# Synchronisation between TensorE and VectorE in the level-by-level intra-chunk recurrence (level scores, key/query widening, running totals)

A Trainium2 kernel in raw Bass, reviewed for correctness before it was run.

## The reference

~~~python
import jax
import jax.numpy as jnp
from jax import lax
import numpy as np
D_MODEL = 1024
BATCH = 1
SEQ = 256
DEPTH = 2
GRID_W = 64
CTX_LEN = 256
CHUNK = 128
ROWS_PER_CHUNK = CHUNK // GRID_W
A_GROUPS = 4
A_DIM = 128
A_WIDTH = A_GROUPS * A_DIM
B_HEADS = 4
B_DIM = 128
B_WIDTH = B_HEADS * B_DIM
MIX_WIDTH = A_WIDTH + B_WIDTH
REC_HEADS = 8
REC_DK = 128
REC_DV = 128
REC_WIDTH = REC_HEADS * REC_DV
SCAN_CHUNK = 64
D_FF = 2816
N_EXPERTS = 8
TOP_K = 2
D_EXPERT = 3584
EPS = 1e-6
F_FLOOR = 1e-30
kernel_name = 'hybrid_fourier_gmlp_hgrn2_moe_dit'
def rmsnorm(x, gain):
    xf = x.astype(jnp.float32)
    y = xf * lax.rsqrt(jnp.mean(xf * xf, axis=-1, keepdims=True) + EPS)
    return (y * gain.astype(jnp.float32)).astype(x.dtype)
def ada_mod(cond, w, b):
    m = jax.nn.silu(cond) @ w + b
    return jnp.split(m[..., None, :], 6, axis=-1)
def modulate(h, shift, scale):
    return h * (1.0 + scale) + shift
def even_mixer(h, w_in, gmlp_w, gmlp_b, w_out, n_chunks):
    bsz, t, _ = h.shape
    p = h @ w_in
    a = p[..., :A_WIDTH].reshape(bsz, t, A_GROUPS, A_DIM)
    uv = jax.nn.gelu(p[..., A_WIDTH:], approximate=False).reshape(bsz, t, 2, B_HEADS, B_DIM)
    u, v = uv[:, :, 0], uv[:, :, 1]
    ya = jnp.real(jnp.fft.fft2(a.astype(jnp.float32), axes=(1, 3), norm='ortho'))
    vf = v.astype(jnp.float32)
    vn = (vf - jnp.mean(vf, axis=-1, keepdims=True)) * lax.rsqrt(jnp.var(vf, axis=-1, keepdims=True) + EPS)
    vn = vn.reshape(bsz, n_chunks, CHUNK, B_HEADS, B_DIM)
    z = jnp.einsum('hts,bnshc->bnthc', gmlp_w.astype(jnp.float32), vn) + gmlp_b.astype(jnp.float32).T[:, :, None]
    yb = u.astype(jnp.float32) * z.reshape(bsz, t, B_HEADS, B_DIM)
    y = jnp.concatenate([ya.reshape(bsz, t, A_WIDTH), yb.reshape(bsz, t, B_WIDTH)], axis=-1)
    return y.astype(h.dtype) @ w_out
def split_heads(a):
    return a.reshape(a.shape[0], a.shape[1], REC_HEADS, -1)
def hgrn_gates(z, lb):
    lb = lb.reshape(REC_HEADS, REC_DK)
    f = lb + (1.0 - lb) * jax.nn.sigmoid(z)
    log_f = jnp.log(jnp.maximum(f, F_FLOOR))
    k = (1.0 - lb) * jax.nn.sigmoid(-z)
    return k, log_f
def rec_query_gate(p):
    q = jax.nn.silu(split_heads(p[..., :REC_WIDTH].astype(jnp.float32))) * REC_DK ** -0.5
    g = p[..., REC_WIDTH:2 * REC_WIDTH]
    return q, g
def rec_state_inputs(p_state, lb_fwd, lb_bwd):
    zf, zb, i = [split_heads(a.astype(jnp.float32)) for a in jnp.split(p_state, 3, axis=-1)]
    return i, hgrn_gates(zf, lb_fwd), hgrn_gates(zb, lb_bwd)
def gla_scan(q, k, v, log_f, s0):
    bsz, t, nh, _ = q.shape
    nc = t // SCAN_CHUNK
    def chunks(a):
        return a.reshape(bsz, nc, SCAN_CHUNK, nh, a.shape[-1]).transpose(1, 0, 3, 2, 4)
    lower = jnp.tril(jnp.ones((SCAN_CHUNK, SCAN_CHUNK), dtype=bool))[:, :, None]
    def step(s, blk):
        qc, kc, vc, gc = blk
        b = jnp.cumsum(gc, axis=2)
        diff = b[:, :, :, None, :] - b[:, :, None, :, :]
        decay = jnp.where(lower, jnp.exp(jnp.where(lower, diff, 0.0)), 0.0)
        scores = jnp.einsum('bhtd,bhsd,bhtsd->bhts', qc, kc, decay)
        o = scores @ vc + jnp.einsum('bhtd,bhde->bhte', qc * jnp.exp(b), s)
        b_end = b[:, :, -1:, :]
        s_new = jnp.exp(b_end[:, :, 0, :, None]) * s + jnp.einsum('bhsd,bhse->bhde', kc * jnp.exp(b_end - b), vc)
        return s_new, o
    s_fin, o = lax.scan(step, s0, (chunks(q), chunks(k), chunks(v), chunks(log_f)))
    return o.transpose(1, 0, 3, 2, 4).reshape(bsz, t, nh, -1), s_fin
def gla_final_state(k, v, log_f):
    b = jnp.cumsum(log_f, axis=1)
    return jnp.einsum('bthd,bthe->bhde', k * jnp.exp(b[:, -1:] - b), v)
def flip(a):
    return jnp.flip(a, axis=1)
def bidir_scan(q, i, fwd, bwd, s_fwd, s_bwd):
    o_f, sf_out = gla_scan(q, fwd[0], i, fwd[1], s_fwd)
    o_b, sb_out = gla_scan(flip(q), flip(bwd[0]), flip(i), flip(bwd[1]), s_bwd)
    return o_f + flip(o_b), sf_out, sb_out
def rec_output(o, g, gain, w_out, dtype):
    bsz, t = o.shape[:2]
    y = rmsnorm(o, gain.reshape(REC_HEADS, REC_DV)) * jax.nn.silu(split_heads(g.astype(jnp.float32)))
    return y.reshape(bsz, t, REC_WIDTH).astype(dtype) @ w_out
def swiglu(h, w1, w3, w2):
    return (jax.nn.silu(h @ w1) * (h @ w3)) @ w2
def moe_swiglu(h, router_w, w1, w3, w2):
    logits = (h @ router_w).astype(jnp.float32)
    top_v, top_i = lax.top_k(logits, TOP_K)
    top_p = jax.nn.softmax(top_v, axis=-1)
    comb = jnp.sum(jax.nn.one_hot(top_i, N_EXPERTS, dtype=jnp.float32) * top_p[..., None], axis=-2).astype(h.dtype)
    y = jnp.zeros_like(h)
    for e in range(N_EXPERTS):
        y = y + comb[..., e:e + 1] * swiglu(h, w1[e], w3[e], w2[e])
    return y
def setup_inputs(seed: int = 0) -> dict:
    key = jax.random.key(seed)
    ks = jax.random.split(key, 24)
    n_even = (DEPTH + 1) // 2
    n_odd = DEPTH // 2
    def nrm(k, shape, scale):
        return jax.random.normal(k, shape, jnp.float32) * scale
    def gain(k, shape, noise=0.02):
        return 1.0 + nrm(k, shape, noise)
    return {
        'x': nrm(ks[0], (BATCH, SEQ, D_MODEL), 1.0),
        'c': nrm(ks[1], (BATCH, D_MODEL), 1.0),
        'ctx': nrm(ks[2], (BATCH, CTX_LEN, D_MODEL), 1.0),
        'c_ctx': nrm(ks[3], (D_MODEL,), 1.0),
        'w_ada': nrm(ks[4], (DEPTH, D_MODEL, 6 * D_MODEL), 0.5 * D_MODEL ** -0.5),
        'b_ada': nrm(ks[5], (DEPTH, 6 * D_MODEL), 0.02),
        'norm_mix': gain(ks[6], (DEPTH, D_MODEL)),
        'norm_ffn': gain(ks[7], (DEPTH, D_MODEL)),
        'norm_out': gain(ks[8], (D_MODEL,)),
        'w_in_even': nrm(ks[9], (n_even, D_MODEL, A_WIDTH + 2 * B_WIDTH), D_MODEL ** -0.5),
        'gmlp_w': nrm(ks[10], (n_even, B_HEADS, CHUNK, CHUNK), 0.5 * CHUNK ** -0.5),
        'gmlp_b': gain(ks[11], (n_even, B_HEADS, CHUNK)),
        'w_out_even': nrm(ks[12], (n_even, MIX_WIDTH, D_MODEL), MIX_WIDTH ** -0.5),
        'w_in_odd': nrm(ks[13], (n_odd, D_MODEL, 5 * REC_WIDTH), D_MODEL ** -0.5),
        'rec_lb': gain(ks[14], (n_odd, 2, REC_WIDTH), 0.1),
        'rec_norm': gain(ks[15], (n_odd, REC_WIDTH)),
        'w_out_odd': nrm(ks[16], (n_odd, REC_WIDTH, D_MODEL), REC_WIDTH ** -0.5),
        'ffn_w1': nrm(ks[17], (n_even, D_MODEL, D_FF), D_MODEL ** -0.5),
        'ffn_w3': nrm(ks[18], (n_even, D_MODEL, D_FF), D_MODEL ** -0.5),
        'ffn_w2': nrm(ks[19], (n_even, D_FF, D_MODEL), D_FF ** -0.5),
        'router_w': nrm(ks[20], (n_odd, D_MODEL, N_EXPERTS), D_MODEL ** -0.5),
        'moe_w1': nrm(ks[21], (n_odd, N_EXPERTS, D_MODEL, D_EXPERT), D_MODEL ** -0.5),
        'moe_w3': nrm(ks[22], (n_odd, N_EXPERTS, D_MODEL, D_EXPERT), D_MODEL ** -0.5),
        'moe_w2': nrm(ks[23], (n_odd, N_EXPERTS, D_EXPERT, D_MODEL), D_EXPERT ** -0.5),
    }
def reference(x, c, ctx, c_ctx, w_ada, b_ada, norm_mix, norm_ffn, norm_out,
              w_in_even, gmlp_w, gmlp_b, w_out_even,
              w_in_odd, rec_lb, rec_norm, w_out_odd,
              ffn_w1, ffn_w3, ffn_w2, router_w, moe_w1, moe_w3, moe_w2):
    bsz, n_lat, _ = x.shape
    rows = n_lat // GRID_W
    lat_chunks = rows // ROWS_PER_CHUNK
    ctx_chunks = ctx.shape[1] // CHUNK
    lb_soft = jax.nn.softmax(rec_lb.astype(jnp.float32), axis=0)
    lower_bounds = jnp.clip(jnp.cumsum(lb_soft, axis=0) - lb_soft[:1], 0.0, 1.0)
    zero_state = jnp.zeros((bsz, REC_HEADS, REC_DK, REC_DV), jnp.float32)
    xc = ctx
    for layer in range(DEPTH):
        last = layer == DEPTH - 1
        j = layer // 2
        sh_m, sc_m, g_m, sh_f, sc_f, g_f = ada_mod(c, w_ada[layer], b_ada[layer])
        sh_mc, sc_mc, g_mc, sh_fc, sc_fc, g_fc = ada_mod(c_ctx, w_ada[layer], b_ada[layer])
        h = modulate(rmsnorm(x, norm_mix[layer]), sh_m, sc_m)
        if layer % 2 == 0:
            y = even_mixer(h, w_in_even[j], gmlp_w[j], gmlp_b[j], w_out_even[j], lat_chunks)
            if not last:
                hc = modulate(rmsnorm(xc, norm_mix[layer]), sh_mc, sc_mc)
                xc = xc + g_mc * even_mixer(hc, w_in_even[j], gmlp_w[j], gmlp_b[j], w_out_even[j], ctx_chunks)
            x = x + g_m * y
        else:
            lb_f, lb_b = lower_bounds[j, 0], lower_bounds[j, 1]
            w_in = w_in_odd[j]
            hc = modulate(rmsnorm(xc, norm_mix[layer]), sh_mc, sc_mc)
            if last:
                ic, fwc, bwc = rec_state_inputs(hc @ w_in[:, 2 * REC_WIDTH:], lb_f, lb_b)
                s_f = gla_final_state(fwc[0], ic, fwc[1])
                s_b = gla_final_state(flip(bwc[0]), flip(ic), flip(bwc[1]))
            else:
                pc = hc @ w_in
                qc, gc = rec_query_gate(pc)
                ic, fwc, bwc = rec_state_inputs(pc[..., 2 * REC_WIDTH:], lb_f, lb_b)
                oc, s_f, s_b = bidir_scan(qc, ic, fwc, bwc, zero_state, zero_state)
                xc = xc + g_mc * rec_output(oc, gc, rec_norm[j], w_out_odd[j], xc.dtype)
            p = h @ w_in
            q, g = rec_query_gate(p)
            i, fw, bw = rec_state_inputs(p[..., 2 * REC_WIDTH:], lb_f, lb_b)
            o, _, _ = bidir_scan(q, i, fw, bw, s_f, s_b)
            x = x + g_m * rec_output(o, g, rec_norm[j], w_out_odd[j], x.dtype)
        hf = modulate(rmsnorm(x, norm_ffn[layer]), sh_f, sc_f)
        if layer % 2 == 0:
            x = x + g_f * swiglu(hf, ffn_w1[j], ffn_w3[j], ffn_w2[j])
            if not last:
                hfc = modulate(rmsnorm(xc, norm_ffn[layer]), sh_fc, sc_fc)
                xc = xc + g_fc * swiglu(hfc, ffn_w1[j], ffn_w3[j], ffn_w2[j])
        else:
            x = x + g_f * moe_swiglu(hf, router_w[j], moe_w1[j], moe_w3[j], moe_w2[j])
            if not last:
                hfc = modulate(rmsnorm(xc, norm_ffn[layer]), sh_fc, sc_fc)
                xc = xc + g_fc * moe_swiglu(hfc, router_w[j], moe_w1[j], moe_w3[j], moe_w2[j])
    return rmsnorm(x, norm_out)
_drawn_inputs = setup_inputs
def setup_inputs(seed=0):
    import zlib
    import numpy as np
    out = dict(_drawn_inputs(seed))
    spreads = {}
    factors = {'ctx': 8.0,
     'c_ctx': 8.0,
     'norm_mix': 6.547,
     'norm_ffn': 10.754,
     'norm_out': 9.193,
     'gmlp_b': 6.526,
     'rec_norm': 25.106}
    for name, (base, spread) in spreads.items():
        noise = np.random.default_rng([zlib.crc32(name.encode()), seed]).standard_normal(out[name].shape)
        drawn = base * np.exp(spread * noise) if base else spread * noise
        out[name] = jnp.asarray(drawn.astype(out[name].dtype))
    for name, factor in factors.items():
        out[name] = (out[name] * factor).astype(out[name].dtype)
    return out
~~~

## The kernel before

This version passed the check below.

Parts that the change does not touch are left out, as marked.

~~~python
from contextlib import ExitStack
import numpy as np
import concourse.bass as bass
from concourse import mybir
F32 = mybir.dt.float32
F32R = mybir.dt.float32r
U8 = mybir.dt.uint8
U32 = mybir.dt.uint32
I32 = mybir.dt.int32
ALU = mybir.AluOpType
ACT = mybir.ActivationFunctionType
AX = mybir.AxisListType
P = 128
D = 1024
KT = D // P
N_LAT = 256
N_CTX = 256
NT = N_LAT + N_CTX
TT = NT // P
LT = N_LAT // P
A_G = 4
B_H = 4
HEADS = 8
HG = 2
NG = HEADS // HG
G_UNITS = 10
OUT_SLOT = 4
R_W = HEADS * P
D_FF = 2816
N_EXP = 8
D_EXP = 3584
EPS = 1e-6
F_FLOOR = 1e-30
LN_NONE = -100.0
BANK = 512
UNIT = 1024
R = 6
LEAD = 5
FF_COLS = 256
FF_IT = D_FF // FF_COLS
FF_HALF = [(0, 6), (6, FF_IT - 6)]
CB = D_EXP // BANK
EXP_KT = D_EXP // P
UP_UNITS = CB * 8
EXP_UNITS = UP_UNITS + EXP_KT
U_IN_EVEN = 0
U_OUT_EVEN = U_IN_EVEN + 12
U_FFN = U_OUT_EVEN + 8
U_IN_ODD = U_FFN + FF_IT * 6
U_OUT_ODD = U_IN_ODD + 40
U_MOE = U_OUT_ODD + 8
C_ID, C_ONE, C_IOTA, C_TRI, C_SEL = 0, 128, 256, 384, 512
C_RES = 520
A_THIRDS = 6
A_COLS = 2048
A_SLOTS = 3
A_FFN = {}
# ... lines 58 to 60 left out
DFT_CS, DFT_CT, DFT_ST = 0, 256, 768
C_DFT = 1280
LEVELS = [1, 2, 4, 8, 16, 32, 64]
C_MASK = len(LEVELS) * P
V_C, V_CC, V_NMIX, V_NFFN, V_NOUT, V_LB, V_RNORM, V_ROWS = 0, 8, 16, 32, 48, 56, 72, 80
SH_M, SC_M, G_M, SH_F, SC_F, G_F = range(6)
ARENA = 14336
X_ROWS = 0
M_A, M_U, M_V, M_ACS, M_GW, M_DFT, M_TMP = 0, 2048, 4096, 6144, 10240, 10752, 12032
MASK_F = 4096
VEC_ROWS, B_ROWS = 12544, 12672
STATS = 13056
GB_ROW = 13312
ADA_ROW = 13824
A_SLOT_AT = [(4096, 9728), (6144, 8192), (6144, 8192), (8192, 10240), (8192, 10240), (8192, 10240)]
NORM_ORDER = [range(KT), (0, 1, 2, 3, 5, 6, 7, 4), (4, 5, 6, 7, 0, 1, 2, 3), range(KT)]
NORM_BANK = [3, 3, 4, 4, 3]
NORM_XC = [None, 0, 0, 4096]
RESID_AT = [0, 0, 16, 24, 32]
NORM_AT = [6144, 8192, 8192, 8192, 8192]
F_HID, F_SIL = 0, 6144
G_LAT = HG * N_LAT
R_KF, R_T, R_KB, R_LF, R_LB, R_V, R_Q, R_G = (G_LAT * k for k in (0, 2, 4, 6, 8, 10, 12, 13))
R_SET = 14 * G_LAT
X_ACC, X_HID, X_SIL, X_Y, X_OUT = 0, 2048, 2560, 3072, 4096
SLOTS = 128
HALF = SLOTS // 2
X_G, X_SPR, X_YS, X_HS, X_SS = 4096, 4608, 5120, 5632, 5888
M_RING = 14
M_SPACE = 6144
QUART = SLOTS // 4
KINDS = "MPSQS"
M_COL = {0: 0, 1: 2, 3: 1}
S_COL = {1: 4, 2: 3, 3: 6, 4: 5, 5: 7}
Q_TURN = KINDS.index("Q")
S_BANK = {"S": 0, "P": 7, "Q": 7}
CAPS = [SLOTS, SLOTS + QUART, SLOTS, HALF, HALF, HALF, QUART, HALF]
FIXED = len(KINDS)
M_TURNS = sum(k != "S" for k in KINDS)
S_TURNS = sum(k != "M" for k in KINDS)
N_OVER = 5
COL_OVER = N_EXP
NO_COL = N_EXP + N_OVER
T_LOOP, T_OVER, T_EXPERT = 0, 1, 2
LEVELS2 = 2 * N_EXP
W_KEY, W_SORT, W_ORD, W_CNT, W_CAP, W_SEL, W_PRE, W_PICK, W_OVER, W_TMP, W_LEFT, W_COMB = (
# ... lines 107 to 114 left out
def adds_before(tau):
    return sum(len(steps_of(k)) for k in KINDS[:tau])
def tally(n, per, k):
    if isinstance(n, tuple):
# ... lines 119 to 127 left out
UNITS = unit_order()
M_AT = {(tau, v): n for n, (tau, part, v) in enumerate(UNITS) if part != "s"}
S_AT = {(tau, v): n for n, (tau, part, v) in enumerate(UNITS) if part == "s"}
M_ORDER = [M_AT[tau, v] for tau in range(FIXED) if KINDS[tau] != "S" for v in range(EXP_UNITS)]
# ... lines 132 to 137 left out
def constants():
# ... lines 139 to 154 left out
    for tt in range(LT):
        d[:, DFT_CT + tt * N_LAT:DFT_CT + (tt + 1) * N_LAT] = np.cos(w[tt * P:(tt + 1) * P])
        d[:, DFT_ST + tt * N_LAT:DFT_ST + (tt + 1) * N_LAT] = -np.sin(w[tt * P:(tt + 1) * P])
    m = np.zeros((P, len(LEVELS), P), np.float32)
    for n, h in enumerate(LEVELS):
        block, side = i // (2 * h), i // h % 2
        m[:, n] = (block[:, None] == block[None, :]) & (side[:, None] != side[None, :])
    return c, m.reshape(P, -1)
def build(nc, x, c, ctx_in, c_ctx, w_ada, b_ada, norm_mix, norm_ffn, norm_out, w_in_even, gmlp_wt, gmlp_b,
# ... lines 164 to 166 left out
    with es:
        def sb(name, shape, dt=F32):
            return es.enter_context(nc.sbuf_tensor(name, shape, dt))
        def sem(name):
            return es.enter_context(nc.semaphore(name))
# ... lines 172 to 211 left out
        ps = es.enter_context(nc.psum_tensor("ps", [P, 8, BANK], F32))
# ... lines 213 to 256 left out
        dg_mm, dg_out, x_mm, x_cp = sem("dg_mm"), sem("dg_out"), sem("x_mm"), sem("x_cp")
        b_rdy, l_wide, l_upd, l_mm, l_cp = sem("b_rdy"), sem("l_wide"), sem("l_upd"), sem("l_mm"), sem("l_cp")
        i_mul, o_mm, o_sq, o_sum = sem("i_mul"), sem("o_mm"), sem("o_sq"), sem("o_sum")
        o_ln, o_std, r32_done, rhi_done, rlo_done = (sem("o_ln"), sem("o_std"), sem("r32_done"),
# ... lines 261 to 286 left out
        def moe_seen(n):
            k = n % M_RING
            earlier = len(range(k, U_MOE, R)) if k < R else 0
            return moe_in[k], 16 * (earlier + n // M_RING + 1)
        hidden_s = scratch[:, 0:EXP_KT * HALF]
# ... lines 292 to 322 left out
        def _(sp):
# ... lines 324 to 345 left out
            for row, n, v in ((V_C, 8, c[0]), (V_CC, 8, c_ctx), (V_NMIX, 16, norm_mix), (V_NFFN, 16, norm_ffn),
                              (V_NOUT, 8, norm_out), (V_LB, 16, rec_lb[0]), (V_RNORM, 8, rec_norm[0])):
                flat = v if len(v.shape) == 1 else v.rearrange("a b -> (a b)")
                sp.dma_start(vr[row:row + n, :], flat.rearrange("(r q) -> r q", q=P)).then_inc(vec_in, 16)
            sp.dma_start(ar(B_ROWS, P)[0:96, :], b_ada.rearrange("l (r q) -> (l r) q", q=P)).then_inc(vec_in, 16)
# ... lines 351 to 437 left out
            with sp.If(n_over):
                with sp.Fori(0, n_over) as j:
                    e = sp.value_load(trips[0:1, bass.ds(j + (T_EXPERT + COL_OVER), 1)], min_val=0, max_val=N_EXP - 1)
                    for v in range(EXP_UNITS):
                        sp.wait_ge(s_used, j * EXP_UNITS + (used + v))
                        moe_load(len(UNITS) + v, expert_unit(v, e))
                sp.nop()
            for t in range(LT):
# ... lines 446 to 449 left out
        def _(pe):
# ... lines 451 to 561 left out
                        m = pe.matmul(ps[:, g, s * 256:(s + 1) * 256], acs[:, tok, g, P:2 * P],
                                      ar(M_DFT + DFT_ST + t * N_LAT, N_LAT), start=False, stop=(t == LT - 1))
                m.then_inc(y_mm, 1)
            pe.wait_ge(dft_out, 8)
            pe.wait_ge(ln_done, 16)
            for h in range(B_H):
                for t in range(TT):
                    m = pe.matmul(ps[:, 4 + h, t * P:(t + 1) * P], ar(M_V + t * BANK + h * P, P),
                                  ar(M_GW + h * P, P), start=(t == 0), stop=False, skip_group_check=True)
                    m = pe.matmul(ps[:, 4 + h, t * P:(t + 1) * P], con[32:33, C_ONE:C_ONE + P],
                                  gb_row[:, h * P:(h + 1) * P], start=False, stop=(t == TT - 1),
                                  skip_group_check=True)
                m.then_inc(y_mm, 1)
            u = U_OUT_EVEN
            def out_even(n, kk, k, blk, hi, lo):
                a, b, kt = kk * BANK + n * P, kk * BANK + (n + 1) * P, 2 * k + kk
                return three(ps[:, 4 * blk + n, :], hi[:, a:b], lo[:, a:b], hh(kt), hl(kt), kt == 0, kt == KT - 1)
            for k in range(4):
                hi, lo = unit(u)
                for kk in range(2):
                    pe.wait_ge(ylo_done, 2 * k + kk + 1 if k >= 2 else 4)
                    for n in range(4):
                        m = out_even(n, kk, k, 0, hi, lo)
                m.then_inc(pe_used, 1)
                u += 1
                if k == 0:
                    pe.wait_ge(y32_done, 1)
                ada_unit(2 * KT + 4 + k, 4, k == 0, k == 3)
            pe.wait_ge(ylo_done, 8)
            for k in range(2):
                hi, lo = unit(u)
                for kk in range(2):
                    for n in (1, 2, 3, 0):
                        if k == 0 and kk == 0 and n == 0:
                            pe.wait_ge(ada_row, 3)
                        m = out_even(n, kk, k, 1, hi, lo)
                m.then_inc(pe_used, 1)
                u += 1
                if k == 1:
                    pe.wait_ge(resid, 1)
                    ada_pick(2, 0)
            ends = [unit(u), unit(u + 1)]
            for n in (1, 2, 3, 0):
                for k in (2, 3):
                    for kk in range(2):
                        m = out_even(n, kk, k, 1, *ends[k - 2])
                    if n == 0:
                        m.then_inc(pe_used, 1)
                if n != 0:
                    m.then_inc(bank_done, 1)
                if n == 1:
                    pe.wait_ge(resid, 4)
                    norm_sum(1, NT, 0, 4)
                if n == 3:
                    norm_sum(1, NT, 4, 5)
            norm_sum(1, NT, 5)
            u = U_FFN
            for half, (first, count) in enumerate(FF_HALF):
                for it in range(first, first + count):
                    bank = 4 * (it % 2)
                    if it == 0:
                        pe.wait_ge(ada_done, 3)
                    if half == 1 and it < first + 2:
                        pe.wait_ge(resid, (12, 16)[it % 2])
                    elif it >= 2:
                        pe.wait_ge(hid_done, it - 1)
                    spare = 4 * ((it + 1) % 2)
                    for w in range(2):
                        if w == 1 and it in (2, 4, 8):
                            pe.wait_ge(ada_half, {2: 3, 4: 4, 8: 5}[it])
                        if w == 1 and it in (3, 5, 9):
                            pe.wait_ge(ada_row, {3: 4, 5: 5, 9: 6}[it])
                        if w == 1 and it in (4, 10):
                            pe.wait_ge(ada_done, {4: 4, 10: 6}[it])
                        for k in range(2):
                            hi, lo = unit(u)
                            for kk in range(4):
                                kt = 4 * k + kk
                                if it == 0 and w == 0:
                                    pe.wait_ge(h_done, KT + kt + 1)
                                for n in range(2):
                                    a, b = kk * FF_COLS + n * P, kk * FF_COLS + (n + 1) * P
                                    m = three(ps[:, bank + 2 * w + n, :], hi[:, a:b], lo[:, a:b], hh(kt), hl(kt),
                                              kt == 0, kt == KT - 1)
                            m.then_inc(pe_used, 1)
                            u += 1
                            if u - 1 - U_FFN in A_FFN:
                                a, first_unit = A_FFN[u - 1 - U_FFN], w == 0 and k == 0
                                if first_unit:
                                    pe.wait_ge(hid_done, it)
                                ada_unit(a, spare + 3, first_unit, w == 1 and k == 1)
                            if it in (3, 5, 9) and w == 1 and k == 0:
                                pe.wait_ge(hid_done, it)
                                ada_pick({3: 3, 5: 4, 9: 5}[it], spare + 2)
                last = first + count - 1
                order = [(n + 4 * ((last + 1) % 2)) % KT for n in range(KT)]
                pe.wait_ge(hid_done, last)
                pe.wait_ge(ada_done, (5, 6)[half])
                by_bank = 3 if half == 1 else 0
                for f in range(2 * count - by_bank):
                    pe.wait_ge(hidlo, 2 * first + f + 1)
                    hi, lo = unit(u)
                    sl = f % 6 * NT
                    for n in order:
                        if f == 0 and n == order[4]:
                            pe.wait_ge(hid_done, last + 1)
                        m = three(ps[:, n, :], hi[:, n * P:(n + 1) * P], lo[:, n * P:(n + 1) * P],
                                  s_hi[:, sl:sl + NT], s_lo[:, sl:sl + NT], f == 0, f == 2 * count - 1)
                    m.then_inc(pe_used, 1)
                    u += 1
            ends = []
            for f in range(2 * count - by_bank, 2 * count):
                pe.wait_ge(hidlo, 2 * first + f + 1)
                ends.append((f, f % 6 * NT) + unit(u))
                u += 1
            for i, n in enumerate(order):
                for f, sl, hi, lo in ends:
                    m = three(ps[:, n, :], hi[:, n * P:(n + 1) * P], lo[:, n * P:(n + 1) * P],
                              s_hi[:, sl:sl + NT], s_lo[:, sl:sl + NT], False, f == 2 * count - 1)
                    if i == KT - 1:
                        m.then_inc(pe_used, 1)
                if i < KT - 1:
                    m.then_inc(bank_done, 1)
                if i >= 2:
                    norm_sum(2, NT, i - 2, i - 1)
            norm_sum(2, NT, KT - 2)
            def project(g, k):
                part, half = k // 2, k % 2
                if half == 0:
                    if part == 0 and g > 0:
                        pe.wait_ge(v_rdy, g)
                    if part == 1 and g > 0:
                        pe.wait_ge(g_rdy, g)
                    if part == 2:
                        pe.wait_ge(z_out, 2 * g + 1)
                    if part == 3:
                        pe.wait_ge(z_out, 2 * g + 2)
                hi, lo = unit(U_IN_ODD + G_UNITS * g + k)
                for kk in range(4):
                    kt = 4 * half + kk
                    if g == 0 and part == 0:
                        pe.wait_ge(h_done, 2 * KT + kt + 1)
                    if part == 2:
                        for t in range(TT):
                            a, b, c = t * P, (t + 1) * P, kk * HG * P
                            m = three(ps[:, t // 2, t % 2 * 256:t % 2 * 256 + 256], hh(kt, a, b), hl(kt, a, b),
                                      hi[:, c:c + HG * P], lo[:, c:c + HG * P], kt == 0 and t % 2 == 0,
                                      kt == KT - 1 and t % 2 == 1, skip_group_check=True)
                        continue
                    for n in range(HG):
                        a, b = (kk * HG + n) * P, (kk * HG + n + 1) * P
                        if part < 2:
                            m = three(ps[:, 2 * part + n, :], hi[:, a:b], lo[:, a:b], hh(kt), hl(kt),
                                      kt == 0, kt == KT - 1)
                        else:
                            m = three(ps[:, part - 1, n * 256:(n + 1) * 256], hi[:, a:b], lo[:, a:b],
                                      hh(kt, 0, N_LAT), hl(kt, 0, N_LAT), kt == 0 and n == 0,
                                      kt == KT - 1 and n == HG - 1, skip_group_check=True)
                m.then_inc(pe_used, 1)
            def out_odd(k, blk):
                hi, lo = unit(U_OUT_ODD + 2 * k + blk)
                pe.wait_ge(rlo_done, 2 * k + 2)
                if k == 0 and blk == 0:
                    pe.wait_ge(g_rdy, NG)
                def part(kk, n):
                    kt, a, b = 2 * k + kk, kk * BANK + n * P, kk * BANK + (n + 1) * P
                    dst = ps[:, 2 * blk + n // 2, n % 2 * 256:n % 2 * 256 + 256]
                    return three(dst, hi[:, a:b], lo[:, a:b], s_hi[:, kt * N_LAT:(kt + 1) * N_LAT],
                                 s_lo[:, kt * N_LAT:(kt + 1) * N_LAT], kt == 0 and n % 2 == 0,
                                 kt == KT - 1 and n % 2 == 1, skip_group_check=True)
                if k == 3:
                    for n in range(4):
                        for kk in range(2):
                            m = part(kk, n)
                        if n % 2:
                            m.then_inc(bank_done if n == 1 else pe_used, 1)
                            if 4 * blk + n > 1:
                                norm_sum(3, N_LAT, 4 * blk + n - 3, 4 * blk + n - 1)
                    return
                for kk in range(2):
                    for n in range(4):
                        m = part(kk, n)
                m.then_inc(pe_used, 1)
            def level(g, n):
                b, hs = base(g), LEVELS[n]
                if n == 0:
                    pe.wait_ge(b_rdy, g + 1)
                    if g > 0:
                        pe.wait_ge(l_cp, len(LEVELS) * g)
                else:
                    pe.wait_ge(l_upd, len(LEVELS) * g + n)
                    if n == 1:
                        pe.wait_ge(dg_out, g + 1)
                    else:
                        pe.wait_ge(l_cp, len(LEVELS) * g + n - 1)
                for seg in range(2):
                    for h in range(HG):
                        at = h * N_LAT + seg * P
                        dst = ps[:, 6 - n % 2, (seg * HG + h) * P:(seg * HG + h + 1) * P]
                        pe.matmul(far(dst, hs), ar(b + R_KF + at, P), far(ar(b + R_T + at, P), hs),
                                  start=True, stop=True, skip_group_check=True)
                        m = pe.matmul(near(dst, hs), ar(b + R_KB + at, P), near(ar(b + R_T + G_LAT + at, P), hs),
                                      start=True, stop=True, skip_group_check=True)
                m.then_inc(l_mm, 1)
            def turned_keys(g, d):
                pe.wait_ge(c_mul, 2 * g + d + 1)
                if d == 0 and g > 0:
                    pe.wait_ge(x_cp, g)
                if d == 1:
                    pe.wait_ge(c_cp, 2 * g + 1)
                kbuf = ctx(base(g) + (R_KF, R_KB)[d])
                for seg in range(2):
                    for h in range(HG):
                        m = pe.transpose(ps[:, 4, (seg * HG + h) * P:(seg * HG + h + 1) * P],
                                         kbuf[:, h, seg * P:(seg + 1) * P], ident)
                m.then_inc(c_tr, 1)
            def outputs(g):
                pe.wait_ge(l_cp, len(LEVELS) * (g + 1))
                pe.wait_ge(x_cp, g + 1)
                pe.wait_ge(i_mul, g + 1)
                if g > 0:
                    pe.wait_ge(o_ln, g)
                b = base(g)
                s0, s1 = ctx(b + R_LF), ctx(b + R_LB)
                for h in range(HG):
                    dst = ps[:, 7, h * 256:(h + 1) * 256]
                    pe.matmul(dst, ar(b + R_V + h * P, P), s0[:, h, :], start=True, stop=False)
                    pe.matmul(dst, ar(b + R_V + HG * P + h * P, P), s1[:, h, :], start=False, stop=False)
                    pe.matmul(dst, ar(b + R_KF + G_LAT + h * P, P), lat(b + R_T)[:, h, :], start=False, stop=False)
                    m = pe.matmul(dst, ar(b + R_KB + G_LAT + h * P, P), ctx(b + R_T)[:, h, :], start=False, stop=True)
                m.then_inc(o_mm, 1)
            def states(g):
                pe.wait_ge(c_cp, 2 * g + 2)
                for d in range(2):
                    kt_ = turned[:, d * 2 * HG * P:(d + 1) * 2 * HG * P].rearrange("p (s h c) -> p s h c", s=2, h=HG)
                    for h in range(HG):
                        for seg in range(2):
                            m = pe.matmul(ps[:, 4, (d * HG + h) * P:(d * HG + h + 1) * P], kt_[:, seg, h, :],
                                          ar(base(g) + R_V + (2 + seg) * HG * P + h * P, P),
                                          start=(seg == 0), stop=(seg == 1))
                m.then_inc(st_mm, 1)
            def diagonal(g):
                pe.wait_ge(b_rdy, g + 1)
                if g > 0:
                    pe.wait_ge(l_cp, len(LEVELS) * g - 1)
                b = base(g)
                kf, kb, q = lat(b + R_KF), lat(b + R_KB), lat(b + R_Q)
                for seg in range(2):
                    for h in range(HG):
                        dst = ps[:, 5, (seg * HG + h) * P:(seg * HG + h + 1) * P]
                        a = slice(seg * P, (seg + 1) * P)
                        pe.matmul(dst, kf[:, h, a], q[:, h, a], start=True, stop=False)
                        m = pe.matmul(dst, kb[:, h, a], q[:, h, a], start=False, stop=True)
                m.then_inc(dg_mm, 1)
            def cross(g):
                pe.wait_ge(l_upd, len(LEVELS) * (g + 1))
                pe.wait_ge(st_cp, g + 1)
                b = base(g)
                for d, (keys, queries) in enumerate(((lat(b + R_KF), lat(b + R_T)), (lat(b + R_KB), ctx(b + R_T)))):
                    s, t = slice(d * P, (d + 1) * P), slice((1 - d) * P, (2 - d) * P)
                    for h in range(HG):
                        m = pe.matmul(ps[:, 4, (d * HG + h) * P:(d * HG + h + 1) * P], keys[:, h, s],
                                      queries[:, h, t], start=True, stop=True)
                m.then_inc(x_mm, 1)
            for g in range(-1, NG + 1):
                rec, end = 0 <= g < NG, g > 0
                for k in range(G_UNITS):
                    if k == 1 and end:
                        outputs(g - 1)
                    if k == 1 and rec:
                        turned_keys(g, 0)
                    if k == 2 and rec:
                        diagonal(g)
                    if 2 <= k < 9 and rec:
                        level(g, k - 2)
                    if k == 3 and end:
                        pe.wait_ge(o_sq, g)
                        pe.matmul(ps[:, 7, :], ones, o_part(g - 1, 1), start=True, stop=True).then_inc(o_sum, 1)
                    if k == 3 and rec:
                        turned_keys(g, 1)
                    if k == 5 and rec:
                        states(g)
                    if k == 9 and rec:
                        cross(g)
                    if g == -1:
                        project(0, k)
                    elif g < NG - 1:
                        project(g + 1, k)
                    elif g == NG - 1 and OUT_SLOT <= k < OUT_SLOT + 6:
                        out_odd((k - OUT_SLOT) // 2, k % 2)
            out_odd(3, 0)
            out_odd(3, 1)
            norm_sum(3, N_LAT, KT - 2)
            pe.wait_ge(rt_rdy, 1)
            for kt in range(KT):
                pe.wait_ge(h_done, 3 * KT + kt + 1)
                for t in range(LT):
                    m = three(ps[:, 2 * t, 0:N_EXP], hh(kt, t * P, (t + 1) * P), hl(kt, t * P, (t + 1) * P),
                              rt_hi[:, kt * N_EXP:(kt + 1) * N_EXP], rt_lo[:, kt * N_EXP:(kt + 1) * N_EXP],
                              kt == 0, kt == KT - 1)
            m.then_inc(lg_mm, 1)
            n = 0
            for part in (h_hi, h_lo):
                for t in range(LT):
                    for kq in range(2):
                        if n >= 4:
                            pe.wait_ge(tk_out, n - 3)
                        for k in range(4):
                            kt = 4 * kq + k
                            m = pe.transpose(ps[:, 4 + n % 4, k * P:(k + 1) * P],
                                             part[:, kt * NT + t * P:kt * NT + (t + 1) * P].bitcast(F32), ident)
                        m.then_inc(tk_mm, 1)
                        n += 1
            pe.wait_ge(pick, 1)
            pe.matmul(ps[:, 1, 0:8], tri, route[:, 0, 32:40], start=True, stop=True)
            pe.matmul(ps[:, 1, 8:16], tri, route[:, 1, 32:40], start=True, stop=False)
            pe.matmul(ps[:, 1, 8:16], ones, route[:, 0, 32:40], start=False, stop=True)
            pe.matmul(ps[:, 1, 16:24], ones, route[:, 0, 32:40], start=True, stop=False)
            pe.matmul(ps[:, 1, 16:24], ones, route[:, 1, 32:40], start=False, stop=True).then_inc(rk_mm, 1)
            def gather_m(m):
                pe.wait_ge(oh_rdy, tally(m, 1, 1))
                for q, part in enumerate((s_hi, s_lo)):
                    for kt in range(KT):
                        for t in range(LT):
                            i = pe.matmul(ps[:, 2 * q + kt // 4, kt % 4 * P:(kt % 4 + 1) * P],
                                          part[:, t * D + kt * P:t * D + (kt + 1) * P], onehot[:, t, :],
                                          start=(t == 0), stop=(t == LT - 1))
                i.then_inc(ga_mm, 1)
            def gather_s(s, bank):
                pe.wait_ge(sx_oh, tally(s, 1, 1))
                for kt in range(KT):
                    for q, part in enumerate((s_hi, s_lo)):
                        for t in range(LT):
                            i = pe.matmul(ps[:, bank, kt * HALF:(kt + 1) * HALF],
                                          part[:, t * D + kt * P:t * D + (kt + 1) * P], onehot_s[:, t, 0:HALF],
                                          start=(q == 0 and t == 0), stop=(q == 1 and t == LT - 1))
                i.then_inc(sx_ga, 1)
            def turn_m(m, cb, adds):
                pe.wait_ge(eu_hid, tally(m, CB, cb + 1))
                if cb == 0:
                    pe.wait_ge(acc_rdy, tally(adds, 2, 1))
                else:
                    pe.wait_ge(et_lo, tally(m, CB, cb))
                for q in range(4):
                    i = pe.transpose(ps[:, 6, q * P:(q + 1) * P], ar(X_HID + q * P, P), ident)
                i.then_inc(et_mm, 1)
            def turn_s(s, cb, bank, adds):
                pe.wait_ge(sx_hid, tally(s, CB, cb + 1))
                if cb == 0:
                    pe.wait_ge(acc_rdy, tally(adds, 2, 1))
                else:
                    pe.wait_ge(sx_t, tally(s, CB, cb))
                for q in range(2):
                    i = pe.transpose(ps[:, bank, q * P:(q + 1) * P], ar(X_HS + q * P, P), ident)
                i.then_inc(sx_mm, 1)
            def scatter(kind, n, half, adds, last_s=None):
                pe.wait_ge(acc_rdy, tally(adds, 2, 1 + half))
                if last_s is not None:
                    pe.wait_ge(sx_y, last_s + 1)
                if kind == "m":
                    pe.wait_ge(sp_rdy, tally(n, 1, 1))
                    pe.wait_ge(ey_lo, tally(n, 2, half + 1))
                    yh, yl = y_parts(half)
                else:
                    pe.wait_ge(sx_y, tally(n, 1, 1))
                if kind == "s" and n == s_index(Q_TURN):
                    for k in range(4):
                        dst = ps[:, 6 + k // 2, k % 2 * 256:k % 2 * 256 + 256]
                        j = (4 * half + k) // 2 * QUART
                        for q in range(2):
                            at = X_YS + q * 256 + k % 2 * P
                            i = pe.matmul(dst, arena[j:j + QUART, at:at + P],
                                          arena[j:j + QUART, X_SPR + q * N_LAT:X_SPR + (q + 1) * N_LAT],
                                          start=(q == 0), stop=(q == 1), tile_position=(j, 0))
                    i.then_inc(sx_sc, 1)
                    return
                for k in range(4):
                    dst = ps[:, 6 + k // 2, k % 2 * 256:k % 2 * 256 + 256]
                    if kind == "m":
                        pe.matmul(dst, yh[:, k * P:(k + 1) * P], spread[:, :], start=True, stop=False)
                        i = pe.matmul(dst, yl[:, k * P:(k + 1) * P], spread[:, :], start=False, stop=True)
# ... lines 943 to 966 left out
            def moe_turn(kind, tau, m, s, prev, adds, nxt):
# ... lines 968 to 970 left out
                if both:
                    places = {2: (4, 8)}[len(steps)]
                else:
                    places = {0: (), 2: (8, 11), 4: (5, 7, 9, 11)}[len(steps)]
                done = (adds[0], adds[1] + len(steps) // 2) if isinstance(adds, tuple) else adds + len(steps) // 2
                def old_outputs(v):
                    if v in places:
# ... lines 978 to 1150 left out
        def _(act):
# ... lines 1152 to 1404 left out
            def moe_turn(kind, tau, m, s, prev, nxt):
                has_m, has_s, both, quart = kind != "S", kind != "M", kind in ("Q", "P"), kind == "Q"
                prev_kind, prev_m, prev_s = prev
                for v in range(EXP_UNITS):
                    if isinstance(tau, int) and not both:
                        split_to(min(splits_by(tau, v), U_MOE + len(M_ORDER)))
                    if v == 1 and prev_kind in ("M", "Q", "P"):
                        out_hi(prev_m)
# ... lines 1413 to 1434 left out
                    if isinstance(tau, int) and both:
                        split_to(min(splits_by(tau, v), U_MOE + len(M_ORDER)))
                    if v == UP_UNITS + 12:
                        next_kind, next_m, next_s = nxt
# ... lines 1439 to 1464 left out
        def _(dve):
# ... lines 1466 to 1710 left out
            def widen(g, n):
                b, hs = base(g), LEVELS[n]
                dve.wait_ge(l_mm, len(LEVELS) * g + n + 1)
                for at, (x, y) in ((R_LF, (R_KF, R_T + hs)), (R_LB, (R_T + G_LAT, R_KB + hs))):
                    total = ar(b + at, G_LAT).rearrange("p (b s c) -> p s b c", s=2, c=hs)[:, :, :, 0:1]
                    v = halves(b + x, b + y, hs)
                    m = dve.tensor_tensor(v, v, total[:, ::-1].broadcast_to([P, 2, G_LAT // (2 * hs), hs]), ALU.mult)
                m.then_inc(l_wide, 1)
                masked(g, n)
                dve.wait_ge(l_wide, len(LEVELS) * g + n + 1)
                for at in (R_LF, R_LB):
                    total = ar(b + at, G_LAT).rearrange("p (b s c) -> p s b c", s=2, c=hs)[:, :, :, 0]
                    m = dve.tensor_tensor(total[:, 0], total[:, 0], total[:, 1], ALU.mult)
                m.then_inc(l_upd, 1)
            def widen_last(g):
                dve.wait_ge(x_mm, g + 1)
# ... lines 1727 to 1731 left out
            def masked(g, n):
                dve.wait_ge(l_mm, len(LEVELS) * g + n + 1)
                if n == 0:
                    dve.wait_ge(mask_rdy, 1)
                    dve.wait_ge(dg_out, g + 1)
                else:
                    dve.wait_ge(l_cp, len(LEVELS) * g + n)
                mk = masks[:, n * P:(n + 1) * P].unsqueeze(1).unsqueeze(1).broadcast_to([P, 2, HG, P])
                dve.copy_predicated(scores(g), mk, by_half(6 - n % 2)).then_inc(l_cp, 1)
# ... lines 1741 to 1955 left out
            def moe_turn(kind, tau, m, s, prev, adds, nxt, m_col, s_col):
                has_m, has_s, both, quart = kind != "S", kind != "M", kind in ("Q", "P"), kind == "Q"
                prev_kind, prev_m, prev_s = prev
                steps = steps_of(prev_kind) if prev_kind else []
                places = {0: (), 2: (5, 7), 4: (4, 5, 6, 7)}[len(steps)]
                for v in range(EXP_UNITS):
                    if isinstance(tau, int) and not both:
                        split_to(min(splits_by(tau, v), U_MOE + len(M_ORDER)))
                    if v == 0 and prev_kind in ("M", "Q", "P"):
                        out_scale(prev_m)
# ... lines 1966 to 1993 left out
                    if isinstance(tau, int) and both:
                        split_to(min(splits_by(tau, v), U_MOE + len(M_ORDER)))
                    if v == 25 and has_m:
                        dve.wait_ge(sp_mm, m + 1)
# ... lines 1998 to 2054 left out
_INS = ["x", "c", "ctx", "c_ctx", "w_ada", "b_ada", "norm_mix", "norm_ffn", "norm_out", "w_in_even", "gmlp_w",
# ... lines 2056 to 2061 left out
def kernel(**inputs):
# ... lines 2063 to 2066 left out
    for name in _INS:
# ... lines 2068 to 2072 left out
        args.append(nc.dram_tensor(f"in_{name}", a.shape, mybir.dt.from_np(a.dtype), kind="ExternalInput").ap())
    for name, a in zip(("cst", "msk"), constants()):
        arrays[name] = a
        args.append(nc.dram_tensor(name, a.shape, mybir.dt.from_np(a.dtype), kind="ExternalInput").ap())
    args.append(nc.dram_tensor("out", (1, N_LAT, D), F32, kind="ExternalOutput").ap())
# ... lines 2078 to 2080 left out
~~~

## The change

Each recurrence group climbs seven block sizes. TensorE computes the cross-block scores of one level, then VectorE widens the keys and queries by the block totals, merges the new scores, and folds the totals for the next level. The change lets TensorE start the next level as soon as the widened keys and queries exist. It no longer sits out the score merge and the folding of the totals, neither of which it reads, so part of the VectorE work moves off the critical path.

~~~diff
--- before.py
+++ after.py
@@ -748,9 +748,9 @@
                     pe.wait_ge(b_rdy, g + 1)
                     if g > 0:
                         pe.wait_ge(l_cp, len(LEVELS) * g)
                 else:
-                    pe.wait_ge(l_upd, len(LEVELS) * g + n)
+                    pe.wait_ge(l_wide, len(LEVELS) * g + n)
                     if n == 1:
                         pe.wait_ge(dg_out, g + 1)
                     else:
                         pe.wait_ge(l_cp, len(LEVELS) * g + n - 1)
~~~

## The check

The check is the build for the chip, then a run in the instruction-level simulator with its race detector on. The run must end, and the outputs must be finite and agree with the reference within bounds. The ways it can end:

A. it passes
B. a data race: two accesses to the same memory (SBUF, PSUM or DRAM) that nothing orders, a PSUM bank conflict among them
C. a semaphore race: a wait that different increments can meet, or an increment or clear that is not ordered with a wait and can change what the wait sees
D. deadlock or hang: instructions wait on each other for ever, whether the build finds the cycle, the simulator stops, or the run times out
E. NaN or inf turns up in an output or on the way
F. wrong values: finite, but they differ from the reference by more than the check allows
G. a read of memory that was never written or still holds another tile's data, or an access out of bounds
H. the build refuses the kernel: no space, an operand or instruction that the hardware rules do not allow, or a check of the builder such as low-precision accumulation
I. the chip stops the program with an error

## The review, before the run

**Direct operands of `level`.** PE reads `R_KF`, `R_KB`, `R_T` and `R_T + G_LAT`. The two `tensor_tensor(v, v, ...)` of `widen` write them, and `m.then_inc(l_wide, 1)` sits on the second. DVE is in order, and the old code used the same last-of-two form for `l_upd`. PE does not read `R_LF`/`R_LB` totals here. Safe.

**Counts.** `l_wide` rises once per `widen`, seven per group. `level(g, n)` needs `7g + n`, which is `widen(g, n-1)`. The DVE wait `7g + n + 1` already used the same arithmetic. The omitted `widen_last` body should not increment it, or that older wait would be loose from g = 1 on. No deadlock: the new wait is met earlier than the old one.

**PSUM.** Level n writes bank `6 - n % 2`. It may now run beside `masked(g, n-1)`, which reads the other bank. Reuse of its own bank is covered by `l_cp >= 7g + n - 1`, which means `masked(g, n-2)` is done. At n = 1, bank 5 is covered by `dg_out >= g + 1`, and `diagonal` waits for `l_cp >= 7g - 1`. No bank conflict.

**WAR on keys.** `widen(g, n)` waits for `l_mm >= 7g + n + 1` before it overwrites what level n read. Unchanged.

**`cross` and `widen_last`.** `cross` still waits for `l_upd >= 7(g+1)`, and `widen_last` waits for `x_mm`. The final totals stay ordered.

**Totals, DVE to DVE: the least trusted place.** At the end of `widen(g, n)`, `total[:, 0] = total[:, 0] * total[:, 1]` writes `R_LF` and `R_LB` at columns that are multiples of 2·hs. The next call, with hs' = 2·hs, reads `total` at exactly those columns. With n = 0, 256 columns of each array are written, and all 256 are read by `widen(g, 1)`. This is a full read-after-write on one engine.

The only wait at the head of `widen(g, n+1)` is `dve.wait_ge(l_mm, len(LEVELS) * g + n + 2)`. Before the change that was enough by a detour: update → `l_upd` → PE `level(g, n+1)` → `l_mm` → DVE. The PE wait on `l_upd` thus carried a VectorE self-dependency.

Now `level(g, n+1)` needs `l_wide >= 7g + n + 1`, signalled before `masked` and before the update. Its other wait, `l_cp >= 7g + n` (or `dg_out` at n + 1 = 1), also predates the update. At g = 0: `l_wide` = 1 and `dg_out` = 1 release level 1, `l_mm` reaches 2, and `widen(0, 1)` may read totals that the update of level 0 has not finished writing. No edge through `l_upd` remains.

`masked(g, n+1)` waits for `l_cp`, but it comes after the widening reads and that count predates the update. The later `l_wide` wait also comes after the reads.

Program order is not a substitute. The Trainium skill's VectorE page says the DRAIN between operations does not make a same-engine read-after-write safe without a semaphore. The kernel agrees: it makes DVE wait on its own `l_wide` merely for a WAR on the totals, and on its own `l_cp` between merges into `scores(g)`.

Could omitted DVE work between two `widen` calls hide it, through a self-wait on something after the update? Possibly for groups where the next group's gates are prepared in between. In group NG-1 there is no further projection to prepare, and at levels 4 to 6 (k = 6 to 8) little remains to interleave. Every pair in all four groups would have to be covered by accident.

**Numerics, shapes, dtypes.** Unchanged. If the simulator executes DVE in order the values may come out right, but the race detector should flag the pair.

Chances: A 9%, B 85%, C 2%, D 1%, E 0.5%, F 1.5%, G 0.5%, H 0.3%, I 0.2%.

Forecast: B.

## The result

The version failed with a data race.

~~~text
RaceCondition: Single-core race (core 0)
READ(arena) without proper synchronization with prior op WRITE(arena) which is DVE instruction #391, but this READ is only synchronized with DVE instructions through #389.
Prior Instruction I-17908 : DVE TensorTensor wait:S[l_wide]>=1 out=[dt.float32@arena_set+3072:[[14336, 128], [2, 256]]] in=[dt.float32@arena_set+3072:[[14336, 128], [2, 256]], dt.float32@arena_set+3073:[[14336, 128], [2, 256]]] op=AluOpType.mult 
Current Instruction I-17913 : DVE TensorTensor wait:S[l_mm]>=2 out=[dt.float32@arena_set:[[14336, 128], [1026, 2], [4, 128], [1, 2]]] in=[dt.float32@arena_set:[[14336, 128], [1026, 2], [4, 128], [1, 2]], dt.float32@arena_set+3074:[[14336, 128], [-2, 2], [4, 128], [0, 2]]] op=AluOpType.mult 
~~~

## The repair

A later version passed the same check. Against the failing version:

~~~diff
--- before.py
+++ after.py
@@ -1704,18 +1704,20 @@
                 dve.tensor_tensor(k, k, decay, ALU.mult).then_inc(c_mul, 1)
             def queries(g):
                 dve.wait_ge(q_rdy, g + 1)
                 for d in range(2):
                     m = dve.tensor_tensor(o_part(g, d), ar(base(g) + R_Q, G_LAT),
                                           ar(base(g) + (R_LF, R_LB)[d], G_LAT), ALU.mult)
                 m.then_inc(b_rdy, 1)
             def widen(g, n):
                 b, hs = base(g), LEVELS[n]
+                if n:
+                    dve.wait_ge(l_upd, len(LEVELS) * g + n)
                 dve.wait_ge(l_mm, len(LEVELS) * g + n + 1)
                 for at, (x, y) in ((R_LF, (R_KF, R_T + hs)), (R_LB, (R_T + G_LAT, R_KB + hs))):
                     total = ar(b + at, G_LAT).rearrange("p (b s c) -> p s b c", s=2, c=hs)[:, :, :, 0:1]
                     v = halves(b + x, b + y, hs)
                     m = dve.tensor_tensor(v, v, total[:, ::-1].broadcast_to([P, 2, G_LAT // (2 * hs), hs]), ALU.mult)
                 m.then_inc(l_wide, 1)
                 masked(g, n)
                 dve.wait_ge(l_wide, len(LEVELS) * g + n + 1)
                 for at in (R_LF, R_LB):
~~~

## Why

**The fault.** In `level`, the change replaces `pe.wait_ge(l_upd, len(LEVELS) * g + n)` with `pe.wait_ge(l_wide, len(LEVELS) * g + n)`. For what TensorE itself reads, the keys and queries, that is enough. But the old wait also carried an order that VectorE needed with itself.

`widen(g, n)` runs in this order on VectorE:

- two widening multiplies, the second with `m.then_inc(l_wide, 1)`;
- `masked(g, n)`, a `copy_predicated` that raises `l_cp`;
- two multiplies that fold the totals in `R_LF` and `R_LB`, the second with `m.then_inc(l_upd, 1)`.

`widen(g, n + 1)` then reads the folded totals. The only wait that `widen` itself places before that read is `dve.wait_ge(l_mm, len(LEVELS) * g + n + 1)`, taken at its own level. Before the change the chain was: fold, `l_upd`, TensorE level, `l_mm`, widening. After it, `l_mm` can be raised by a level released by `l_wide`, before the fold. The level's other wait does not help: `dg_out` at n = 1, and `l_cp >= 7g + n - 1` above that, both come before the fold.

**The message, decoded.** `G_LAT` is 2 × 256 = 512, so `R_LF` is 6 × 512 = 3072.

- The prior instruction writes `arena_set+3072:[[14336, 128], [2, 256]]` and also reads `+3073`, after `wait:S[l_wide]>=1`. That is the `R_LF` fold of `widen(0, 0)`, with hs = 1.
- The current instruction has `wait:S[l_mm]>=2`, so g = 0 and n = 1. Its output starts at `R_KF` = 0, with a stride of 1026 = `R_T` (1024) + hs (2).
- Its second input, `+3074:[[14336, 128], [-2, 2], [4, 128], [0, 2]]`, covers offsets 2 and 0 of each block of four columns. Those are exactly the 256 columns that the fold writes.

The numbers fit as well. If #391 is the `R_LF` fold, #390 is the `copy_predicated` and #389 the second widening multiply, which raises `l_wide`. "Only synchronized … through #389" is then precisely the reach of the new wait. This numbering is inferred from code order and supposes that the waits in between take no number.

**The repair.** The order comes from `dve.wait_ge(l_upd, len(LEVELS) * g + n)`, placed ahead of the widening reads. `l_upd` reaches 7g + n when the fold of `widen(g, n-1)` is done, so VectorE now waits directly on its own producer. This is a real ordering edge, not a silenced check. The change's early start stays: `level` still waits on `l_wide`.

At n = 0 there is no earlier fold in the group, so the guard leaves that trip out. The passing run shows that nothing else was needed there. It also shows that the rest of the relaxation, TensorE starting beside `masked` and the folds, is sound under the check.

**Not settled.** The tool stopped at the first pair. The `R_LB` pair follows from the same lines, but neither it nor the later levels and groups were reported. Whether the values would have come out wrong is not shown, nor is any gain in time.

## On a chip

Harm is possible but not shown: the Trainium skill's VectorE page says that program order and the DRAIN do not make a same-engine read-after-write safe, so without the wait the widening could multiply by stale totals and give wrong numbers with no error. The same page reports that one intervening VectorE operation removed the staleness it measured, and in the code each fold and its reader have at least one multiply between them (`R_LB`'s fold, then `R_LF`'s widening), so the fault might stay hidden. No chip run is shown.

## The review in hindsight

The review was right in letter, place and mechanism. The deciding step was asking who else had relied on the removed wait: "The PE wait on `l_upd` thus carried a VectorE self-dependency." It then traced g = 0 with numbers (`l_wide` = 1, `dg_out` = 1, `l_mm` = 2) and predicted all 256 columns. The tool reported exactly that pair, and `wait:S[l_mm]>=2` is the wait the review named.

One small flaw lies in its appeal to the VectorE page. It said the DRAIN does not suffice "without a semaphore", but left out that one intervening VectorE operation also removed the effect in the measured cases. Here such an operation exists, so the page supports the checker's rule more firmly than it supports harm on a chip. The forecast of a race did not depend on this.

The doubt that work in the left-out parts might lie between two `widen` calls was fair, and the run showed that no such work ordered the first pair.

## What to carry to other kernels

When a wait on one engine is moved to an earlier signal, checking what that engine reads is not enough. List every order that passed through the old wait, including a chain that leaves an engine and comes back to it. If engine X writes, engine Y waits for it, and X then waits only on Y before reading, relaxing Y's wait to a signal raised before that write removes the order that X had through Y. Unless another chain carries that order, X needs a wait or an explicit drain that does, such as the direct wait on its own semaphore used here. The race detector did not accept program order on VectorE in place of that wait here.
